# A change to a kernel

A Trainium2 kernel in raw Bass. Each change is traced through the code before it is run; then its result is given, and at the end why.

## The inputs

From the reference program:

~~~python
D_MODEL = 2048
BATCH = 1
SEQ = 256
DEPTH = 2
CHUNK = 64
N_META = 16
Q_BLOCK = 128
N_MIXERS = 2
RMS_EPS = 1e-6
DA_HEADS = 8
DA_HEAD_DIM = D_MODEL // (2 * DA_HEADS)
DA_V_DIM = 2 * DA_HEAD_DIM
ROPE_THETA = 500000.0
ROPE_DIM = DA_HEAD_DIM // 4
POOL_WINDOWS = (2, 4, 8, 16)
POOL_GROUPS = len(POOL_WINDOWS)
POOL_GROUP_DIM = D_MODEL // POOL_GROUPS
N_ATTN_LAYERS = (DEPTH + 1) // 2
N_POOL_LAYERS = DEPTH // 2
DEPTH_2 = 1
PLE_DIM = 256
NORM_EPS = 1e-6
RW_HEADS = 16
RW_HEAD_DIM = 64
RW_WIDTH = RW_HEADS * RW_HEAD_DIM
RW_DECAY_LORA = 64
RW_A_LORA = 64
RW_GATE_LORA = 160
RW_GN_EPS = 64e-5
RW_COLS = 3 * RW_WIDTH + RW_DECAY_LORA + RW_A_LORA + RW_GATE_LORA
RW_SPLITS = (RW_WIDTH, 2 * RW_WIDTH, 3 * RW_WIDTH, 3 * RW_WIDTH + RW_DECAY_LORA, 3 * RW_WIDTH + RW_DECAY_LORA + RW_A_LORA)
MLA_HEADS = 8
MLA_Q_RANK = 512
MLA_KV_RANK = 512
MLA_NOPE = 128
MLA_ROPE = 64
MLA_V = 128
MLA_COLS = MLA_Q_RANK + MLA_KV_RANK + MLA_ROPE
ROPE_BASE = 10000.0
D_FF = 5632
def setup_inputs(seed=0):
    out = dict(first_inputs(seed))
    for name, value in second_inputs(seed + 1).items():
        if name != "x":
            out[name + "_2"] = value
    return out
def setup_inputs(seed=0):
    import zlib
    import numpy as np
    out = dict(_drawn_inputs(seed))
    spreads = {}
    factors = {'pre_mix_norm_2': 2.904,
     'rw_w2_2': 8.0,
     'rw_k_k_2': 7.636,
     'rw_lnx_w_2': 35.959,
     'rw_lnx_b_2': 36.711,
     'mla_q_norm_2': 8.0,
     'mla_kv_norm_2': 8.0,
     'post_mix_norm_2': 5.35,
     'pre_ffn_norm_2': 4.68,
     'conv_b_2': 4.758,
     'post_ffn_norm_2': 22.845,
     'ple_norm_2': 30.396}
    for name, (base, spread) in spreads.items():
        noise = np.random.default_rng([zlib.crc32(name.encode()), seed]).standard_normal(out[name].shape)
        drawn = base * np.exp(spread * noise) if base else spread * noise
        out[name] = __import__('jax').numpy.asarray(drawn.astype(out[name].dtype))
    for name, factor in factors.items():
        out[name] = (out[name] * factor).astype(out[name].dtype)
    return out
~~~

## The kernel

This version passes the check below. Parts that the changes do not touch are left out, as marked.

~~~python
from contextlib import ExitStack
import math
import numpy as np
import concourse.bass as bass
from concourse import mybir
F32 = mybir.dt.float32
F32R = mybir.dt.float32r
I32 = mybir.dt.int32
ALU = mybir.AluOpType
ACT = mybir.ActivationFunctionType
AX = mybir.AxisListType
P = 128
D = 2048
META = 16
SEQ = 256
ROWS = META + SEQ
KT = D // P
# ... lines 18 to 22 left out
HEAD_V = 256
# ... lines 24 to 27 left out
RW_N = 64
# ... lines 29 to 32 left out
MLA_SCALE = 192 ** -0.5
# ... lines 34 to 43 left out
PARAMS_OF = [
    ("pre0", 16), ("pre1", 16), ("post0", 16), ("post1", 16), ("subln", 2), ("lam", 4), ("pool_scale", 16),
# ... lines 46 to 49 left out
PARAM, N_PARAMS = {}, 0
# ... lines 51 to 53 left out
CONSTS_OF = [("ident", 128), ("ones", 128), ("head_ones", 128)]
CONSTS_FIRST = [("rope_cos", ROWS), ("rope_sin", ROWS)]
CONSTS_RW = [("before", 64), ("upto", 64), ("after", 64), ("eye", 64), ("level0_t", 64)] + [
    (f"level{n}", 64) for n in range(6)] + [("head_sel", 40), ("centre", 128)]
def columns(table):
    at, n = {}, 0
    for name, count in table:
        at[name] = (n, n + count)
        n += count
    return at, n
def stage_consts():
    def fill(table, parts):
        at, n = columns(table)
# ... lines 67 to 72 left out
    base = fill(CONSTS_OF, {"ident": np.eye(P), "ones": np.ones((P, P)), "head_ones": head})
# ... lines 74 to 79 left out
    parts = {"before": i < t, "upto": i <= t, "after": i > t, "eye": i == t}
# ... lines 81 to 87 left out
def at(value, i, step):
    return value if i is None else i * step + value
class Steps:
    def __init__(self, engine, sem):
        self.engine, self.sem, self.n, self.turn, self.per = engine, sem, 0, None, 0
# ... lines 93 to 104 left out
class Chip:
    def __init__(self, nc, ctx):
# ... lines 107 to 111 left out
        self.xa = [self.sb(ctx, f"xa_{x}", [P, KT, ROWS], F32R) for x in ("hi", "lo")]
# ... lines 113 to 117 left out
        self.ps = ctx.enter_context(nc.psum_tensor("banks", [P, 8, 512], F32))
# ... lines 119 to 125 left out
    def const(self, name):
        a, b = columns(CONSTS_OF)[0][name]
        return self.consts[:, a:b]
    def param(self, name, k, rows=P):
        return self.params[0:rows, PARAM[name] + k:PARAM[name] + k + 1]
def wide(table, n):
    return table.unsqueeze(1).to_broadcast([P, n, table.shape[1]])
# ... lines 133 to 147 left out
def products(c, pe, n, x, tiles, outs, cols, first, last, i=None, step=0, ready=None, each=False, before=None, halves=(0, 1), used=True, single=None):
    w_hi, w_lo = c.w_hi[n % RAW], c.w_lo[n % RAW]
    x_hi, x_lo = x
    for half in halves:
        pe.wait_ge(c.sem("lo_done"), at(2 * n + half + 1, i, 2 * step))
        pair = tiles[2 * half:2 * half + 2]
        if single and half == 0:
            (k, tile), pair = pair[0], pair[1:]
            pe.wait_ge(c.sem("x_hi_ready"), KT * single + 1)
            for j, out in outs:
                a = slice(j * P, j * P + P)
                pe.matmul(out, w_hi[:, k, a], x_hi[:, tile, cols], start=True, stop=False)
                pe.matmul(out, w_lo[:, k, a], x_hi[:, tile, cols], start=False, stop=False)
            pe.wait_ge(c.sem("x_one"), single)
            for j, out in outs:
                pe.matmul(out, w_hi[:, k, j * P:j * P + P], x_lo[:, tile, cols], start=False, stop=False)
        if ready is not None:
            pe.wait_ge(c.sem("x_ready"), ready + half + 1)
        for j, out in outs:
            if before and j in before and half == halves[0]:
                before[j]()
            for k, tile in pair:
                a = slice(j * P, j * P + P)
                begin, end = first and k == tiles[0][0], last and k == tiles[-1][0]
                pe.matmul(out, w_hi[:, k, a], x_hi[:, tile, cols], start=begin, stop=False)
                pe.matmul(out, w_hi[:, k, a], x_lo[:, tile, cols], start=False, stop=False)
                done = pe.matmul(out, w_lo[:, k, a], x_hi[:, tile, cols], start=False, stop=end)
            if each and half and j < 3:
                done.then_inc(c.sem("tile_done"), 1)
    if used:
        done.then_inc(c.sem("slot_used"), 1)
def banks(c, half, length):
    return [(j, c.ps[:, 4 * half + j, 0:length]) for j in range(4)]
# ... lines 181 to 202 left out
def kept_products(c, pe, tiles):
    for _ in range(tiles):
# ... lines 205 to 213 left out
        pe.matmul(out, w_hi, c.xa[0][:, k, BOTH], start=k == 0, stop=False)
        pe.matmul(out, w_hi, c.xa[1][:, k, BOTH], start=False, stop=False)
        m = pe.matmul(out, w_lo, c.xa[0][:, k, BOTH], start=False, stop=k == KT - 1)
# ... lines 217 to 219 left out
def kept_take(c, dve, t, g):
# ... lines 221 to 223 left out
    dve.tensor_tensor(c.h[:, g, 0:SEQ], c.ps[:, 6 + g % 2, 0:SEQ], t["rs"][:, BOTH], ALU.mult).then_inc(c.sem("gate_kept"), 1)
def sum_squares(c, pe, acc, bank, cols, ready, value, done):
    pe.wait_ge(ready, value)
    n = cols.stop - cols.start
    for j in range(4):
        m = pe.matmul(c.ps[:, bank, 0:n], c.const("ones"), acc[:, j, cols], start=j == 0, stop=j == 3)
    m.then_inc(done, 1)
def root(c, act, bank, out, cols, ready, value, done, width=D, eps="eps", at=0):
    act.wait_ge(ready, value)
    act.activation(out[:, cols], c.ps[:, bank, at:at + cols.stop - cols.start], ACT.Sqrt,
                   bias=c.eps[eps], scale=1.0 / width).then_inc(done, 1)
def begin_dve(c, dve, st, cols, g_pre):
    def low(q):
        for k in range(2 * q, 2 * q + 2):
            dve.wait_ge(c.sem("x_hi_ready"), k + 1)
            m = dve.scalar_tensor_tensor(out=c.xa[1][:, k, cols], in0=c.h[:, k, cols], scalar=c.param(g_pre, k),
                                         in1=c.xa[0][:, k, cols].bitcast(F32), op0=ALU.mult, op1=ALU.subtract)
# ... lines 241 to 254 left out
def begin_act(c, act, cols, g_pre):
    def operand(kg):
        act.wait_ge(c.sem(f"h_in{kg}"), 16)
        for q in range(2 * kg, 2 * kg + 2):
            for k in range(2 * q, 2 * q + 2):
                act.activation(c.xa[0][:, k, cols], c.h[:, k, cols], ACT.Copy, scale=c.param(g_pre, k)).then_inc(c.sem("x_hi_ready"), 1)
# ... lines 261 to 263 left out
    act.copy(c.small[:, 4:5], c.eps["eps"])
# ... lines 265 to 282 left out
def boundary_dve(c, dve, st, t, b, norm, cols, g_pre, between, gained=None):
    dve.wait_ge(c.sem("root_done"), norm + 1)
    st.did(dve.reciprocal(t["rs"][:, cols], t["sd"][:, cols]))
    done = PAIRS * (b - 1)
    def scaled(q):
# ... lines 288 to 290 left out
        dve.tensor_tensor(yq, yq, wide(t["rs"][:, cols], 2), ALU.mult).then_inc(c.sem("y_scaled"), 1)
    def scaled_one(k):
        if gained is not None:
            dve.wait_ge(c.sem("y_gained"), gained + k + 1)
        return dve.tensor_tensor(c.y[:, k, cols], c.y[:, k, cols], t["rs"][:, cols], ALU.mult)
    def updated_one(k, done_by):
        dve.tensor_tensor(c.h[:, k, cols], c.h[:, k, cols], c.y[:, k, cols], ALU.add).then_inc(c.sem(done_by), 1)
    def low_one(k, done_by):
        dve.wait_ge(c.sem("x_hi_ready"), KT * b + k + 1)
        if g_pre is None:
            m = dve.tensor_tensor(c.xa[1][:, k, cols], c.h[:, k, cols], c.xa[0][:, k, cols].bitcast(F32), ALU.subtract)
        else:
            m = dve.scalar_tensor_tensor(out=c.xa[1][:, k, cols], in0=c.h[:, k, cols], scalar=c.param(g_pre, k),
                                         in1=c.xa[0][:, k, cols].bitcast(F32), op0=ALU.mult, op1=ALU.subtract)
# ... lines 305 to 310 left out
    def low(q):
        if g_pre is None:
            pair = slice(2 * q, 2 * q + 2)
            dve.wait_ge(c.sem("x_hi_ready"), KT * b + 2 * q + 2)
            dve.tensor_tensor(c.xa[1][:, pair, cols], c.h[:, pair, cols], c.xa[0][:, pair, cols].bitcast(F32),
# ... lines 316 to 346 left out
def boundary_act(c, act, b, cols, g_pre, between):
    for q in range(PAIRS):
        for k in range(2 * q, 2 * q + 2):
# ... lines 350 to 353 left out
            if g_pre is None:
                m = act.copy(c.xa[0][:, k, cols], c.h[:, k, cols])
            else:
                m = act.activation(c.xa[0][:, k, cols], c.h[:, k, cols], ACT.Copy, scale=c.param(g_pre, k))
# ... lines 358 to 367 left out
def h_sums_pe(c, pe, cols, squares):
    pe.wait_ge(c.sem("squares_ready"), squares)
    for bank, a, part in spare(cols):
        m = pe.matmul(c.ps[:, bank, a:a + part.stop - part.start], c.const("ones"), c.y[:, 0, part], start=True, stop=True)
    m.then_inc(c.sem("stats_done"), 1)
def pre_root_act(c, act, t, norm, cols):
    act.wait_ge(c.sem("stats_done"), norm + 1)
    for bank, a, part in spare(cols):
        m = act.activation(t["sd"][:, part], c.ps[:, bank, a:a + part.stop - part.start], ACT.Sqrt, bias=c.eps["eps"], scale=1.0 / D)
    m.then_inc(c.sem("root_done"), 1)
def pre_root_dve(c, dve, st, t, norm, cols):
    dve.wait_ge(c.sem("root_done"), norm + 1)
    st.did(dve.reciprocal(t["rs"][:, cols], t["sd"][:, cols]))
# ... lines 381 to 384 left out
def first_two_pe(c, pe, n0, x, b, cols, squares, chunks):
    keep_busy(c, pe, 8, c.consts, 1)
    for slot, m in enumerate(FIRST_TWO):
# ... lines 388 to 390 left out
        outs, part = chunks[half]
        products(c, pe, n0 + slot, x, [(k, 4 * s + k) for k in range(4)], outs, part, s == 0, s == 3,
                 ready=None if half else x_before(b) + 2 * s, single=b if m == 0 else None)
Y_SQUARED, Y_ADDED = 7, 4
def y_sums_begin_pe(c, pe, t, base, cols, bank, a):
    pe.wait_ge(c.sem("y_added"), Y_ADDED * (base // 4) + (3 if base == 12 else 4))
    for j in range(2 if base == 12 else 1):
        pe.matmul(c.ps[:, bank, a:a + cols.stop - cols.start], c.const("ones"), t["acc"][:, j, cols], start=j == 0, stop=False)
def y_sums_end_pe(c, pe, t, base, cols, bank, a):
    for j in range(4):
        pe.wait_ge(c.sem("y_squared"), Y_SQUARED * (base // 4) + 3 + j + 1)
        m = pe.matmul(c.ps[:, bank, a:a + cols.stop - cols.start], c.const("ones"), t["sq"][:, j, cols], start=False, stop=j == 3)
    m.then_inc(c.sem("stats_done"), 1)
def y_stage_pe(c, pe, t, n0, x, cols, base, wait_x=None, ready=None, second=None, chunks=range(4)):
    for chunk in chunks:
        if chunk == 1 and second:
            second()
        if chunk >= 2:
            pe.wait_ge(c.sem("y_taken"), base + chunk - 1)
        for s in range(4):
# ... lines 411 to 415 left out
            products(c, pe, n0 + 4 * chunk + s, x, [(k, 4 * s + k) for k in range(4)],
                     banks(c, chunk % 2, cols.stop - cols.start), cols, s == 0, s == 3,
                     ready=None if ready is None or chunk else ready + 2 * s, each=chunk == s == 3,
                     single=ready // PAIRS if ready is not None and chunk == s == 0 else None)
    y_sums_end_pe(c, pe, t, base, cols, 0, 0)
def gained(c, act, chunk, j, cols, g_post, src):
    k = 4 * chunk + j
    return act.activation(c.y[:, k, cols], src, ACT.Copy, scale=c.param(g_post, k))
def sqrt_table(c, act):
    act.activation(c.small[:, 5:6], c.small[:, 4:5], ACT.Sqrt)
def y_take_act(c, act, chunk, done, cols, base, t, g_post):
    n, half = cols.stop - cols.start, 4 * (chunk % 2)
    bank = lambda j: c.ps[:, half + j, 0:n]
# ... lines 429 to 463 left out
def y_stage_split(c, split, take, n0, begun=2, first=4):
    for m in range(begun, 18):
# ... lines 466 to 469 left out
        elif m == first + 1:
            take(0, n0 + first)
        elif m % 4 == 1 and m > 5:
            take((m - 5) // 4, n0 + m - 1)
BLOCKS = [(0, 0, 16, 16), (1, 0, 64, 80), (1, 64, 128, 144), (2, 0, 64, 208), (2, 64, 128, 272)]
QUERIES = [(0, 16), (16, 144), (144, 272)]
# ... lines 476 to 481 stand in the diff
    def part(kg):
        ks = slice(4 * kg, 4 * kg + 4)
        sp.dma_start(c.h[:, ks], a["h0"][:, ks]).then_inc(c.sem(f"h_in{kg}"), 16)
    slot(0)
    sp.dma_start(c.params[:], a["params"]).then_inc(c.sem("params_in"), 16)
    part(0)
    part(1)
    slot(1)
    part(2)
    part(3)
# ... lines 492 to 495 left out
def attn_pe(c, t, pe):
    ps, S = c.ps, c.sem
# ... lines 498 to 503 left out
    def out_slot(slot, s, half, js, **how):
        pe.wait_ge(S("z_lo_ready"), 2 * s + 2)
        outs = banks(c, half, ROWS)
        products(c, pe, FIRST_SLOT["attn_out"] + slot, c.xb, [(k, 4 * s + k) for k in range(4)], [outs[j] for j in js],
                 slice(0, ROWS), s == 0, False, **how)
    G_FIRST = (2, 3, 0, 1)
    def values():
        for j in range(2):
            for kb, (a, b) in enumerate(SEEN_BY):
                m = pe.matmul(ps[:, 6 + j, a:b], t["vn"][:, kb, j * P:j * P + P], t["at"][:, kb, a:b],
                              start=kb == 0, stop=kb == 2)
        m.then_inc(S("values_done"), 1)
# ... lines 516 to 531 stand in the diff
                tiles = [(k, 4 * s + k) for k in range(4)]
                if h == 0 and s == 3:
                    products(c, pe, 3, c.xa, tiles, outs, slice(0, ROWS), False, False, ready=6, halves=(0,), used=False)
                    begin_sums()
# ... lines 536 to 546 stand in the diff
            scores(h)
        if old:
            if not cur:
                w("at_ready", h - 1)
# ... lines 551 to 560 stand in the diff
        if h > HEADS:
            out_slot(3, 0, 1, (0, 1), used=False)
            w("o_ready", h - 1)
            out_slot(3, 0, 1, (2,), used=False)
        if old:
            if cur:
# ... lines 567 to 569 left out
            for j in range(tiles):
                m = pe.matmul(ps[:, 5 if cur else 7, 0:ROWS], c.const("ones"), t["osq"][:, j, :], start=j == 0, stop=j == tiles - 1)
# ... lines 572 to 576 left out
            w("oroot_done", h - 1)
            out_slot(3, 0, 1, (3,))
            out_slot(4, 1, 1, (3,))
        if cur:
            w("a_ready", h)
            if old:
# ... lines 583 to 588 stand in the diff
            pe.transpose(ps[:, 7, 0:128], a[:, 1, P:2 * P], idt)
# ... lines 590 to 597 stand in the diff
            out_slot(2, 2, 0, (2, 3), halves=(1,))
    head(0, None, True, False, False)
    head(1, None, True, True, False)
    with pe.Fori(0, HEADS - 2) as i:
        head(2, i, True, True, True)
    head(HEADS, None, False, True, True)
    head(HEADS + 1, None, False, False, True)
def attn_act(c, t, act):
    ps, S = c.ps, c.sem
    begin_act(c, act, slice(0, ROWS), "pre0")
    def head(h, i, proj, cur, old):
        n = 8 * h
        w = lambda sem, v: act.wait_ge(S(sem), at(v, i, 1))
        sp = lambda s: split_hi(c, act, n + s, i, 8)
        if proj:
            if h:
                sp(2)
# ... lines 615 to 621 stand in the diff
            sp(2)
        if cur:
            if h == 1:
                act.wait_ge(S("lam_steps"), 3)
                act.activation(t["lam"][:, 2:4], t["lam"][:, 6:8], ACT.Exp).then_inc(S("lam_steps"), 1)
            w("negmax_ready", h)
            if old:
                w("a_ready", h - 1)
            for comp in range(2):
                if comp and proj:
                    sp(6)
                for q, a, b, keys in BLOCKS:
                    s = SCORES_AT[q]
                    m = act.activation(t["p"][a:b, comp, q, 0:keys], ps[a:b, 4 + comp, s:s + keys], ACT.Exp,
                                       bias=t["st"][a:b, 6 + 3 * comp + q:7 + 3 * comp + q], scale=SCALE,
# ... lines 637 to 649 left out
        if old:
            w("osum_done", h - 1)
            act.activation(t["so"][:], ps[:, 5 if cur else 7, 0:ROWS], ACT.Sqrt, bias=c.eps["eps"],
                           scale=1.0 / HEAD_V).then_inc(S("oroot_done"), 1)
# ... lines 654 to 660 left out
        if proj:
            if not cur:
                sp(9)
            w("g_ready", h + 1)
            g = c.y[:, bass.ds(at(2 * h, i, 2), 2), :]
            act.activation(g, g, ACT.Silu).then_inc(S("gate_ready"), 1)
        if old:
            w("z_ready", h - 1)
            act.copy(c.xb[0][:, bass.ds(at(2 * h - 4, i, 2), 2), :], t["o"][:]).then_inc(S("z_hi_ready"), 1)
# ... lines 670 to 675 left out
def attn_pool(c, t, pool, st):
    S = c.sem
# ... lines 678 to 680 left out
    pool.memset(t["vt"][:], 0.0)
    pool.memset(t["st"][:, 12:18], 1.0)
    pool.memset(t["st"][:, 0:12], 0.0).then_inc(S("zeros"), 1)
def attn_dve(c, t, dve, st):
    ps, S = c.ps, c.sem
# ... lines 686 to 689 left out
    lam = c.params[:, PARAM["lam"]:PARAM["lam"] + 4].rearrange("p (a b) -> p a b", b=2)
    dve.tensor_tensor(t["lam"][:, 0:2], lam[:, :, 0], lam[:, :, 1], ALU.mult).then_inc(S("lam_steps"), 1)
# ... lines 692 to 701 left out
        q = t["qk"][0:32, j:j + 2, :]
        dve.tensor_tensor(t["osq"][0:32], q, wide32(cos, 2), ALU.mult)
        st.did(dve.stream_shuffle(t["rot"][0:32], q, swap))
        st.did(dve.tensor_tensor(t["rot"][0:32], t["rot"][0:32], wide32(sin, 2), ALU.mult))
        return dve.tensor_tensor(q, t["osq"][0:32], t["rot"][0:32], ALU.add)
    def head(h, i, proj, cur, old):
# ... lines 708 to 713 stand in the diff
                sp(3)
            sp(4)
            if h == 0:
# ... lines 717 to 723 stand in the diff
            dve.tensor_tensor(t["qk"][:], ps[:, 0:4, 0:ROWS], wide(t["rs"][:], 4), ALU.mult).then_inc(S("keys_taken"), 1)
            w("keys_taken", h + 1)
            sp(5)
        elif cur:
            sp(2)
            w("scores_done", h)
# ... lines 730 to 748 left out
        if cur:
            if h == 1:
                dve.wait_ge(S("lam_steps"), 4)
                st.did(dve.scalar_tensor_tensor(out=t["lam"][:, 4:5], in0=t["lam"][:, 2:3], scalar=LAM_INIT,
                                                in1=t["lam"][:, 3:4], op0=ALU.add, op1=ALU.subtract))
            w("probs_ready", h)
            st.did(dve.reciprocal(t["st"][:, 18:24], t["st"][:, 12:18]))
            st.did(dve.tensor_scalar(t["st"][:, 21:24], t["st"][:, 21:24], t["lam"][:, 4:5], None, ALU.mult))
# ... lines 757 to 761 left out
                                             in1=t["p"][:, 1, q, :], op0=ALU.mult, op1=ALU.subtract)
            m.then_inc(S("a_ready"), 1)
        if proj:
            sp(8)
            if old:
                dve.wait_ge(S("osq_ready"), at(2 * (h - 1) - 1, i, 2))
                dve.tensor_tensor(t["osq"][:, 0, :], t["osq"][:, 0, :], t["osq"][:, 1, :], ALU.add).then_inc(S("osq_ready"), 1)
# ... lines 769 to 782 stand in the diff
            dve.tensor_copy(t["vn"][:, 0:2, :], ps[:, 4, :].rearrange("p (b n) -> p b n", b=2)).then_inc(S("vn_ready"), 1)
        if old:
            w("oroot_done", h - 1)
            st.did(dve.reciprocal(t["ro"][:], t["so"][:]))
            w("o_ready", h - 1)
            st.did(dve.tensor_tensor(t["o"][:], t["o"][:], wide(t["ro"][:], 2), ALU.mult))
            w("gate_ready", h - 1)
            for j in range(2):
                m = dve.scalar_tensor_tensor(out=t["o"][:, j, :], in0=t["o"][:, j, :], scalar=t["gain"][:, j:j + 1],
                                             in1=c.y[:, bass.ds(at(2 * h - 4 + j, i, 2), 1), :].rearrange("p a r -> p (a r)"),
# ... lines 793 to 796 left out
            zs = bass.ds(at(2 * h - 4, i, 2), 2)
# ... lines 798 to 809 left out
def mid_pe(c, t, pe):
    S = c.sem
# ... lines 812 to 815 left out
    products(c, pe, n0 + 5, c.xb, t4(3), banks(c, 0, ROWS), R, False, True)
    products(c, pe, n0 + 6, c.xb, t4(2), banks(c, 1, ROWS), R, False, False)
    products(c, pe, n0 + 7, c.xb, t4(3), banks(c, 1, ROWS), R, False, True)
    y_stage_pe(c, pe, t, n0, c.xb, R, 0, chunks=(2, 3))
    n0 = FIRST_SLOT["pool_in"]
    first_two_pe(c, pe, n0, c.xa, 1, R, 2, [(banks(c, g, ROWS - POOL_FROM[g]), slice(POOL_FROM[g], ROWS)) for g in range(2)])
    def chunk(n, half, free, cols, i=None):
        pe.wait_ge(S("pool_in_taken"), at(free, i, 2))
        for s in range(4):
            products(c, pe, n + s, c.xa, [(k, 4 * s + k) for k in range(4)], banks(c, half, cols.stop - cols.start), cols,
# ... lines 826 to 831 left out
    for g in range(4):
        pe.wait_ge(S("pool_in_taken" if g < 2 else "pooled_done"), 7 + g if g < 2 else g - 1)
        pe.wait_ge(S("mixed_ready"), g + 1)
        products(c, pe, FIRST_SLOT["pool_group"] + g, c.xb, [(k, 4 * g + k) for k in range(4)],
                 banks(c, g % 2, SEQ), BOTH, True, True)
    n0 = FIRST_SLOT["pool_out"]
    pe.wait_ge(S("pooled_done"), 3)
    y_stage_pe(c, pe, t, n0, c.xa, BOTH, 4, lambda s: pe.wait_ge(S("pooled_ready"), s + 1))
MIXED_AT = {8: 0, 11: 1, 15: 2, 20: 3}
POOL_FROM = [ROWS - SEQ - width for width in POOL_WINDOWS]
def mid_act(c, t, act):
    S = c.sem
# ... lines 844 to 846 left out
    root(c, act, 0, t["sd"], R, S("stats_done"), 2, S("root_done"))
# ... lines 848 to 868 left out
    for g in range(4):
        split_hi(c, act, n0 + 34 + g)
        act.wait_ge(S("pooled_done"), g + 1)
        act.copy(c.xa[0][:, 4 * g:4 * g + 4, BOTH], t["tmp"][:, :, BOTH]).then_inc(S("pooled_hi"), 1)
    n0 = FIRST_SLOT["pool_out"]
    y_stage_split(c, lambda n: split_hi(c, act, n), lambda chunk, n: y_take_act(c, act, chunk, n, BOTH, 4, t, "post1"), n0)
    root(c, act, 0, t["sd"], BOTH, S("stats_done"), 4, S("root_done"))
# ... lines 876 to 878 left out
    S = c.sem
# ... lines 880 to 896 left out
def mid_dve(c, t, dve, st):
    S, ps = c.sem, c.ps
# ... lines 899 to 907 left out
    for m in range(4, 34):
# ... lines 909 to 913 left out
        if m % 4 == 1 and m > 5 or m == 6:
# ... lines 915 to 920 left out
            dve.tensor_tensor(out, ps[:, 4 * (chunk % 2):4 * (chunk % 2) + 4, 0:cols.stop - cols.start], wide(t["rs"][:, cols], 4),
# ... lines 922 to 931 left out
    for g in range(4):
# ... lines 933 to 942 left out
        dve.tensor_tensor(c.xa[1][:, 4 * g:4 * g + 4, BOTH], t["tmp"][:, :, BOTH], c.xa[0][:, 4 * g:4 * g + 4, BOTH].bitcast(F32),
# ... lines 944 to 952 left out
def angles_begin_dve(c, t, dve, st):
# ... lines 954 to 960 left out
    for part in parts:
        st.did(dve.scalar_tensor_tensor(out=x[:], in0=turns[:], scalar=-part, in1=x[:], op0=ALU.mult, op1=ALU.add))
# ... lines 963 to 969 left out
def shifted(c, dve, st, t, half, tiles, mu, mu_at, out, taken, split=None, behind=None):
    z = t["zp"]
    dve.memset(z[:, :, 0:1], 0.0)
    turn = c.turns[taken] = c.turns.get(taken, 0) + 1
    dve.tensor_tensor(z[:, 0:tiles, 1:257], c.ps[:, 4 * half:4 * half + tiles, 0:SEQ], wide(t["rs"][:, BOTH], tiles),
# ... lines 975 to 993 left out
def norm_back(c, pe, t, src, count):
    pe.wait_ge(c.sem("norm_inverted"), count)
    for j in range(4):
        for p in range(2):
            spread = c.const("ident")[0:32, 2 * j + p:2 * j + p + 1].to_broadcast([32, 64])
# ... lines 999 to 1001 left out
def rw_pe(c, t, pe):
    ps, S = c.ps, c.sem
    first_two_pe(c, pe, FIRST_SLOT["rw_down"], c.xa, 2, BOTH, 3, [(banks(c, 0, SEQ)[:3], BOTH), (banks(c, 1, SEQ), BOTH)])
    t4 = lambda s: [(k, 4 * s + k) for k in range(4)]
    ones = c.const("head_ones")
    at_, cuts = [slice(0, 64), slice(64, 128)], [slice(64 * x, 64 * x + 64) for x in range(CHUNKS)]
    def head_sums(src, bank, done):
        for j in range(4):
            m = pe.matmul(ps[:, bank + j // 2, 256 * (j % 2):256 * (j % 2) + 256], ones, src[:, j, :], start=True, stop=True)
        m.then_inc(S(done), 1)
    for b in range(2):
# ... lines 1013 to 1015 left out
        for s in range(4 if b else 0):
            products(c, pe, n + s, c.xa, t4(s), banks(c, 1, SEQ), BOTH, s == 0, s == 3)
# ... lines 1018 to 1037 left out
        for s in range(4):
            if s == 1:
                products(c, pe, n + 6, c.xa, t4(1), banks(c, 1, SEQ), BOTH, False, False, halves=(0,), used=False)
# ... lines 1041 to 1044 left out
                products(c, pe, n + 6, c.xa, t4(1), banks(c, 1, SEQ), BOTH, False, False, halves=(1,))
                continue
            products(c, pe, n + 5 + s, c.xa, t4(s), banks(c, 1, SEQ), BOTH, s == 0, s == 3)
# ... lines 1048 to 1051 left out
        for s in range(4):
            products(c, pe, n + 10 + s, c.xa, t4(s), banks(c, 1, SEQ), BOTH, s == 0, s == 3)
# ... lines 1054 to 1110 left out
        for src, base in ((t["bt"], 0), (t["kt"], 2), (t["v"], 4)):
            for j in range(4):
                for cc in range(2):
                    out = ps[:, base + j // 2, 128 * (2 * (j % 2) + cc):128 * (2 * (j % 2) + cc) + 128]
                    part = src[:, j, 128 * cc:128 * cc + 128]
                    if base == 4:
                        m = pe.matmul(out, part, mask_of(t, "centre"), start=True, stop=True)
                    else:
                        m = pe.transpose(out, part, c.const("ident"))
# ... lines 1120 to 1165 left out
def rw_act(c, t, act):
    ps, S = c.ps, c.sem
# ... lines 1168 to 1182 left out
    for b in range(2):
# ... lines 1184 to 1190 left out
        for bank, out, name in ((0, t["w"], "w0"), (2, t["a"], "a0")):
            for j in range(4):
                m = act.activation(out[:, j, :], ps[:, bank + j // 2, 256 * (j % 2):256 * (j % 2) + 256], ACT.Sigmoid,
                                   bias=c.param(name, 4 * b + j))
# ... lines 1195 to 1198 left out
        for j in range(4):
            act.activation(t["bon"][:, j, :], t["k"][:, j, :], ACT.Square, scale=c.param("k_k", 4 * b + j))
        for j in range(4):
            m = act.activation(t["kk"][:, j, :], t["k"][:, j, :], ACT.Copy, scale=c.param("k_k", 4 * b + j))
# ... lines 1203 to 1205 left out
        act.activation(t["bon"][0:32, 0, :], ps[0:32, 2, 0:SEQ], ACT.Sqrt).then_inc(S("kk_rooted"), 1)
# ... lines 1207 to 1209 left out
        act.activation(t["w"][:], t["w"][:], ACT.Exp, scale=-DECAY)
        act.activation(t["cs"][:], t["tt4"], ACT.Exp, scale=-DECAY).then_inc(S("act_step"), 1)
        act.wait_ge(S("act_step"), b + 2)
        act.activation(t["tt4"], t["tt4"], ACT.Exp, scale=DECAY).then_inc(S("exps_ready"), 1)
# ... lines 1214 to 1251 left out
def rw_root(c, t, act, b):
    act.wait_ge(c.sem("vars_done"), b + 1)
    act.activation(t["sq"][0:32, 0, :], c.ps[0:32, 2, 0:SEQ], ACT.Sqrt, bias=c.eps["rw"][0:32],
                   scale=1.0 / RW_N).then_inc(c.sem("vars_rooted"), 1)
def rw_pool(c, t, pool, st, a):
    S = c.sem
    pool.wait_ge(S("stats_done"), 5)
# ... lines 1259 to 1266 left out
    for b in range(2):
# ... lines 1268 to 1282 left out
        for level in range(1, 6):
# ... lines 1284 to 1286 left out
            pool.tensor_tensor(t["lm"][:], t["ll"][:], wide(mask, 16), ALU.mult).then_inc(S("masked_ready"), 1)
def rw_dve(c, t, dve, st):
    ps, S = c.ps, c.sem
    n = FIRST_SLOT["rw_down"]
    masks, _ = columns(CONSTS_RW)
    mask = lambda name, k=16: wide(t["masks"][:, masks[name][0]:masks[name][1]], k)
# ... lines 1293 to 1297 left out
    dve.wait_ge(S("root_done"), 5)
    st.did(dve.reciprocal(t["rs"][:, BOTH], t["sd"][:, BOTH]))
# ... lines 1300 to 1315 left out
    for b in range(2):
# ... lines 1317 to 1376 left out
        dve.tensor_tensor(t["la"][:], gram(2, 0), mask("before"), ALU.mult)
# ... lines 1378 to 1380 left out
        for level in range(1, 6):
# ... lines 1382 to 1392 left out
            elif level < 4:
# ... lines 1394 to 1456 left out
def mla_pe(c, t, rw, pe):
    ps, S = c.ps, c.sem
    n = FIRST_SLOT["mla_in"]
    low_bank = lambda x: ps[:, 4 - 4 * x, SEQ:2 * SEQ]
    def low_sums(x):
        pe.wait_ge(S("low_squared"), x + 2)
        tiles = 4 if x else 1
        for j in range(tiles):
            m = pe.matmul(low_bank(x), c.const("ones"), t["sq4"][:, j, :], start=j == 0, stop=j == tiles - 1)
        m.then_inc(S("low_summed"), 1)
    for x in range(2):
# ... lines 1468 to 1471 left out
        for s in range(4):
            products(c, pe, n + 4 * x + s, c.xa, [(k, 4 * s + k) for k in range(4)], banks(c, 1 - x, SEQ), BOTH, s == 0, s == 3)
# ... lines 1474 to 1481 left out
    for x in range(7):
        if x == 0:
            pe.wait_ge(S("low_rooted"), 1)
        elif x == 1:
# ... lines 1486 to 1490 left out
        outs = banks(c, (x + 1) % 2, SEQ)
        products(c, pe, n + x, c.xb, [(k, (8 if x < 3 else 12) + k) for k in range(4)], outs[1:] + outs[:1], BOTH, True, True,
                 before={0: lambda: pe.wait_ge(S("low_rooted"), 2)} if x == 1 else None)
    def v_turned(x):
        pe.wait_ge(S("up_taken"), x + 1)
        for j in range(4):
            for kb in range(2):
                m = pe.transpose(ps[:, V_BANK[x] + kb, P * j:P * j + P], t["vt4"][:, j, P * kb:P * kb + P], c.const("ident"))
        m.then_inc(S("v_turned"), 1)
    def scores(h):
        e, bank = h % 2, h % 2
# ... lines 1502 to 1507 left out
    def turned(h):
        bank = 2 + h % 2
        pe.wait_ge(S("mla_probs"), h + 1)
        pe.transpose(ps[:, bank, 0:P], t["pm"][:, h % 2, 0, 0:P], c.const("ident"))
        pe.transpose(ps[:, bank, P:2 * P], t["pm"][:, h % 2, 1, 0:P], c.const("ident"))
        pe.transpose(ps[:, bank, 2 * P:3 * P], t["pm"][:, h % 2, 1, P:2 * P], c.const("ident")).then_inc(S("mla_turned"), 1)
# ... lines 1514 to 1537 left out
def mla_act(c, t, rw, act):
    ps, S = c.ps, c.sem
    n = FIRST_SLOT["mla_in"]
    def low_root(x):
        act.wait_ge(S("low_summed"), x + 1)
        act.activation(t["low_rs"][:, x, :], ps[:, 4 - 4 * x, SEQ:2 * SEQ], ACT.Sqrt, bias=c.eps["eps"], scale=1.0 / 512).then_inc(S("low_rooted"), 1)
    for m in range(2, 10):
# ... lines 1545 to 1550 left out
        if m in (5, 9):
# ... lines 1552 to 1556 left out
            for j in range(4):
                m_ = act.activation(c.xb[0][:, 8 + 4 * x + j, BOTH], t["low"][:, 4 * x + j, :], ACT.Copy,
                                    scale=c.param(("q_norm", "kv_norm")[x], j))
# ... lines 1560 to 1582 left out
    def exps(h):
# ... lines 1584 to 1586 left out
        for i, (b, a, z, keys) in enumerate(MLA_BLOCKS):
            m = act.activation(t["pm"][a:z, h % 2, b, 0:keys], ps[a:z, h % 2, SEQ * b:SEQ * b + keys], ACT.Exp,
                               bias=t["ms"][a:z, h % 2, 2 + b:3 + b], scale=MLA_SCALE, accum_out=t["ms"][a:z, h % 2, 4 + b:5 + b])
# ... lines 1590 to 1612 left out
def mla_dve(c, t, rw, dve, st):
    ps, S = c.ps, c.sem
# ... lines 1615 to 1624 left out
    for m in range(5, 10):
        if m in (5, 9):
# ... lines 1627 to 1630 left out
            dve.tensor_tensor(t["low"][:, 4 * x:4 * x + 4, :], ps[:, 4 * (1 - x):4 * (1 - x) + 4, 0:SEQ], wide(t["rs"][:, BOTH], 4),
# ... lines 1632 to 1647 left out
    for x in range(7):
# ... lines 1649 to 1654 left out
        dve.tensor_tensor(outs[x], ps[:, half:half + 4, 0:SEQ], wide(t["low_rs"][:, x // 3 if x < 6 else 1, :], 4),
# ... lines 1656 to 1665 left out
        if x == 3:
            dve.tensor_tensor(t["vt4"][:], t["vt4"][:], wide(t["sin2"][:], 4), ALU.mult)
            st.did(dve.tensor_tensor(t["qp"][:], t["qp"][:], wide(t["cos2"][:], 4), ALU.mult))
# ... lines 1669 to 1711 left out
def mix_pe(c, t, pe):
    S = c.sem
    n = FIRST_SLOT["mix"]
    t4 = lambda s: [(k, 4 * s + k) for k in range(4)]
    def chunk(number, n, x, tiles):
        if number >= 2:
            pe.wait_ge(S("mix_taken"), number - 1)
        for s, ks in enumerate(tiles):
            products(c, pe, n + s, x, ks, banks(c, number % 2, SEQ), BOTH, s == 0, s == len(tiles) - 1)
# ... lines 1721 to 1727 left out
    for k in range(2, 4):
        first = n + 8 + 12 * (k - 2)
        for x in range(2):
            chunk(4 * k - 4 + x, first + 4 * x, c.xa, [t4(s) for s in range(4)])
# ... lines 1732 to 1735 left out
    y_stage_pe(c, pe, t, n, c.xa, BOTH, 8, lambda s: pe.wait_ge(S("mix_ready"), s + 1))
MIX_TAKES = {5: 0, 9: 1, 11: 2, 13: 3}
def mix_act(c, t, act):
    S = c.sem
    n = FIRST_SLOT["mix"]
    def operand(kg):
        ks = slice(4 * kg, 4 * kg + 4)
        act.wait_ge(S("mixed"), kg + 1)
        act.copy(c.xa[0][:, ks, BOTH], c.y[:, ks, 0:SEQ]).then_inc(S("mix_hi"), 1)
# ... lines 1745 to 1769 left out
    root(c, act, 0, t["sd"], BOTH, S("stats_done"), 6, S("root_done"))
    split_hi(c, act, n + 18)
    boundary_act(c, act, 3, BOTH, "pre_ffn", {1: lambda: split_hi(c, act, FIRST_SLOT["ffn"] + 3)})
def mix_dve(c, t, dve, st):
    S, ps = c.sem, c.ps
    n = FIRST_SLOT["mix"]
    def operand(kg):
        ks = slice(4 * kg, 4 * kg + 4)
        dve.wait_ge(S("mix_hi"), kg + 1)
        dve.tensor_tensor(c.xa[1][:, ks, BOTH], c.y[:, ks, 0:SEQ], c.xa[0][:, ks, BOTH].bitcast(F32),
# ... lines 1780 to 1796 left out
    for k in range(2, 4):
        first = n + 8 + 12 * (k - 2)
        gates = [t["gates"][x][:] for x in range(2)]
        for m in range(2, 14):
# ... lines 1801 to 1803 left out
            if m in MIX_TAKES:
                x = MIX_TAKES[m]
                number = 4 * k - 4 + x
                if x < 2:
                    dve.wait_ge(S("slot_used"), first + m - 1)
                    dve.tensor_tensor(gates[x], ps[:, 4 * (x % 2):4 * (x % 2) + 4, 0:SEQ], wide(t["rs"][:, BOTH], 4),
# ... lines 1810 to 1819 left out
def ffn_pe(c, t, pe):
    S = c.sem
    n = FIRST_SLOT["ffn"]
    t4 = lambda s: [(k, 4 * s + k) for k in range(4)]
    first_two_pe(c, pe, n, c.xa, 3, BOTH, 4, [(banks(c, half, SEQ), BOTH) for half in range(2)])
    def down(n, x, operand, cols, i=None, each=False):
        products(c, pe, n + x, operand, [(k, k) for k in range(4)], banks(c, x % 2, SEQ), cols, True, True, i, 12, each=each)
    with pe.Fori(0, FF_STEPS - 1) as i:
        for x in range(2):
# ... lines 1829 to 1834 left out
            for s in range(4):
                products(c, pe, n + 8 + 4 * x + s, c.xa, t4(s), banks(c, x, SEQ), BOTH, s == 0, s == 3, i, 12)
# ... lines 1837 to 1843 left out
    def ple(half):
# ... lines 1845 to 1847 left out
        for chunk in range(2):
            if half == 0:
                pe.wait_ge(S("down_taken"), 4 * (FF_STEPS - 1) + 1 + chunk)
            elif chunk:
# ... lines 1852 to 1864 left out
    for x in range(4):
        pe.wait_ge(S("e_taken" if x < 2 else "y_taken"), x + 1 if x < 2 else 12 + x - 1)
        down(n, x, c.xa, BOTH, each=x == 3)
# ... lines 1868 to 1871 left out
    def gate(slot, chunk, s, which=None):
        n = FIRST_SLOT["ple_gate"] + slot
        w_hi, w_lo = c.w_hi[n % RAW], c.w_lo[n % RAW]
        x_hi = lambda k, tile: c.xa[0][:, 4 * s + k, META + P * tile:META + P * tile + P]
        x_lo = lambda k, tile: c.xa[1][:, 4 * s + k, META + P * tile:META + P * tile + P]
# ... lines 1877 to 1879 left out
        def tile_products(part, ks):
            out, tile, cols = part
# ... lines 1882 to 1889 left out
        for half in range(2):
# ... lines 1891 to 1903 left out
            for part in parts:
                m = tile_products(part, ks)
# ... lines 1906 to 1910 left out
    pe.wait_ge(S("root_done"), 8)
# ... lines 1912 to 1916 left out
    def turned(tile):
        for x in range(4):
            pe.wait_ge(S("ple_gated"), (1, 2, 2, 3, 3, 4, 5, 6)[4 * tile + x])
            for k in range(4):
                out = c.ps[:, H_BANK[4 * tile + x], P * k:P * k + P]
                turn = c.h[:, 4 * x + k, META + P * tile:META + P * tile + P]
                if (tile, x) in BY_DIAGONAL:
                    m = pe.matmul(out, turn, c.const("ident"), start=k == 0, stop=False)
# ... lines 1925 to 1958 left out
    at = {"sum": 34, "root": 36, "rs": 38}[what] + tile
# ... lines 1960 to 1963 left out
def ffn_act(c, t, act):
    S = c.sem
    n = FIRST_SLOT["ffn"]
    def scaled(x, f, i):
# ... lines 1968 to 1970 left out
        for j in range(4):
            tile = 44 * x + 4 * f + j
            m = act.activation(t["conv"][x][:, j, :], t["up"][x][:, j, 2:], ACT.Identity,
                               bias=conv_param(c, 3, tile, i), scale=conv_param(c, 2, tile, i))
# ... lines 1975 to 2005 left out
    act.copy(c.xa[0][:, 0:4, BOTH], t["ff"][:]).then_inc(S("ff_hi"), 1)
# ... lines 2007 to 2062 left out
    def rooted(tile):
        act.wait_ge(S("squares_ready"), 5 + tile)
        act.activation(row_norm(c, "root", tile), row_norm(c, "sum", tile), ACT.Sqrt, bias=c.eps["eps"],
                       scale=1.0 / D).then_inc(S("root_done"), 1)
# ... lines 2067 to 2093 left out
def ffn_pool(c, t, pool, st, a):
    S = c.sem
    pool.wait_ge(S("stats_done"), 7)
# ... lines 2097 to 2104 left out
def ffn_dve(c, t, dve, st):
    S, ps = c.sem, c.ps
    n = FIRST_SLOT["ffn"]
    out = lambda x: ps[:, 4 * (x % 2):4 * (x % 2) + 4, 0:SEQ]
    def taken(x, f, i, done):
        dve.wait_ge(S("slot_used"), done)
        dve.tensor_tensor(t["up"][x][:, :, 2:], out(x), wide(t["rs"][:, BOTH], 4), ALU.mult).then_inc(S("up_out_taken"), 1)
# ... lines 2112 to 2174 left out
    dve.tensor_tensor(c.xa[1][:, 0:4, BOTH], t["ff"][:], c.xa[0][:, 0:4, BOTH].bitcast(F32), ALU.subtract).then_inc(S("ff_ready"), 1)
# ... lines 2176 to 2202 left out
    def squared_last():
        part = y[:, 1, last_part(1)]
# ... lines 2205 to 2209 left out
    def reciprocal(tile):
        dve.wait_ge(S("root_done"), 9 + tile)
        st.did(dve.reciprocal(row_norm(c, "rs", tile), row_norm(c, "root", tile)))
    def row_out(tile, x):
        dve.wait_ge(S("turned"), HEADS + 4 * tile + x + 1)
        dve.scalar_tensor_tensor(out=y[:, tile, of_chunk(x)], in0=e[:, tile, of_chunk(x)], scalar=row_norm(c, "rs", tile),
                                 in1=ps[:, H_BANK[4 * tile + x], :], op0=ALU.mult, op1=ALU.add).then_inc(S("h_ready"), 1)
# ... lines 2217 to 2247 left out
    dve.tensor_scalar(diagonal(t), c.const("ident"), row_norm(c, "rs", 1), None, ALU.mult).then_inc(S("squares_ready"), 1)
# ... lines 2249 to 2259 left out
def program(nc, a):
    with ExitStack() as ctx:
        c = Chip(nc, ctx)
        c.turns, c.kept = {}, 0
        c.eps = {"eps": c.small[:, 0:1], "rw": c.small[:, 1:2]}
# ... lines 2265 to 2292 left out
        with ExitStack() as second:
# ... lines 2294 to 2318 left out
            late = place(second, [(f"late_{n}", [P, 4, ROWS]) for n in ("acc", "sq", "tmp")])
            late = {n: late[f"late_{n}"] for n in ("acc", "sq", "tmp")}
# ... lines 2321 to 2344 left out
        S = c.sem
# ... lines 2346 to 2401 left out
        for part in parts:
# ... lines 2403 to 2459 left out
    for half, part in enumerate(e.transpose(2, 1, 0, 3, 4).reshape(2, P, 4, SLOT_N)):
# ... lines 2461 to 2511 left out
~~~

## The check

Each version is built for the chip and then run in the instruction-level simulator with its race detector on. The run must end, and the outputs must be finite and agree with the reference within bounds. A version can fail by a data race, a semaphore race, a deadlock, NaN or inf, wrong values, a read of memory that it has not written, or a refusal by the build. The simulator fills memory that was never written with NaN and refuses most reads of bytes that still belong to an earlier tile.

## Change 1, to the kernel above

~~~diff
--- before.py
+++ after.py
@@ -476,6 +476,7 @@
 SCORES_AT = [0, 16, 160]
 SEEN_BY = [(0, 272), (80, 272), (208, 272)]
 SCALE = 128 ** -0.5
+HALF_ROWS = ROWS // 2
 def begin_load(c, t, sp, a):
     def slot(n):
         sp.dma_start(c.raw[n][:], a["weights"][n]).then_inc(c.raw_full[n], 16)
@@ -516,16 +517,22 @@
     def begin_sums():
         pe.wait_ge(S("consts_in"), 32)
         pe.wait_ge(S("squares_ready"), 1)
-        for j in range(2):
-            m = pe.matmul(ps[:, 7, 0:ROWS], c.const("ones"), c.y[:, j, :], start=j == 0, stop=j == 1)
+        for part in range(2):
+            for j in range(2):
+                m = pe.matmul(ps[:, 6 + part, ROWS:ROWS + HALF_ROWS], c.const("ones"), c.y[:, j, HALF_ROWS * part:HALF_ROWS * (part + 1)],
+                              start=j == 0, stop=j == 1)
         m.then_inc(S("stats_done"), 1)
         pe.wait_ge(S("lam_steps"), 1)
-        pe.matmul(ps[:, 4, 0:2], c.const("ones"), t["lam"][:, 0:2], start=True, stop=True).then_inc(S("lam_steps"), 1)
+        pe.matmul(ps[:, 7, ROWS + HALF_ROWS:ROWS + HALF_ROWS + 2], c.const("ones"), t["lam"][:, 0:2], start=True, stop=True).then_inc(S("lam_steps"), 1)
     def head(h, i, proj, cur, old):
         s0 = 8 * h
         w = lambda sem, v: pe.wait_ge(S(sem), at(v, i, 1))
-        if h:
-            free = {2: lambda: w("g_ready", h), 0: lambda: w("values_out_taken", h)}
+        free = {2: lambda: w("g_ready", h), 0: lambda: w("values_out_taken", h)} if h > 1 else None
+        second = banks(c, 1 if h == 0 else 0, ROWS)
+        if h == 1:
+            second = [(j, ps[:, 4 + j, 0:ROWS]) for j in (2, 3)] + second[0:2]
+        late = {0: {2: lambda: pe.wait_ge(S("root_done"), 1), 3: lambda: pe.wait_ge(S("lam_steps"), 3)},
+                1: {0: lambda: pe.wait_ge(S("keys_taken"), 2)}}.get(h)
         if proj:
             for s in range(4):
                 outs = [banks(c, 0, ROWS)[j] for j in G_FIRST]
@@ -536,11 +543,13 @@
                     products(c, pe, 3, c.xa, tiles, outs, slice(0, ROWS), False, True, ready=6, halves=(1,))
                     continue
                 products(c, pe, s0 + s, c.xa, tiles, outs,
-                         slice(0, ROWS), s == 0, s == 3, i, 8, ready=None if h else 2 * s, before=free if h and s == 0 else None)
+                         slice(0, ROWS), s == 0, s == 3, i, 8, ready=None if h else 2 * s, before=free if s == 0 else None)
         if h == HEADS:
             out_slot(0, 0, 0, G_FIRST, before=free)
         if cur:
             w("qk_ready", h)
+            if h == 1:
+                pe.wait_ge(S("values_out_taken"), 1)
             if old:
                 w("at_ready", h - 1)
                 w("vn_ready", h - 1)
@@ -551,10 +560,13 @@
                 w("vn_ready", h - 1)
             values()
         if proj:
-            w("keys_taken", h + 1)
+            if h == 1:
+                pe.wait_ge(S("g_ready"), 1)
+            elif h:
+                w("keys_taken", h + 1)
             for s in range(4):
-                products(c, pe, s0 + 4 + s, c.xa, [(k, 4 * s + k) for k in range(4)], banks(c, 0, ROWS),
-                         slice(0, ROWS), s == 0, s == 3, i, 8)
+                products(c, pe, s0 + 4 + s, c.xa, [(k, 4 * s + k) for k in range(4)], second, slice(0, ROWS), s == 0, s == 3, i, 8,
+                         before=late if s == 0 else None)
         if h == HEADS:
             out_slot(1, 1, 0, range(4))
             out_slot(2, 2, 0, range(4), halves=(0,), used=False)
@@ -583,6 +595,11 @@
                 w("o_ready", h - 1)
             idt = c.const("ident")
             a = t["a"].rearrange("p (t k) -> p t k", t=3)
+            for j in range(2):
+                pe.transpose(ps[:, 4, j * P:j * P + P], t["vt"][:, j, 0:P], idt)
+                pe.transpose(ps[:, 4, 256 + j * P:384 + j * P], t["vt"][:, j, P:2 * P], idt)
+            if h == 1:
+                pe.wait_ge(S("g_ready"), 2)
             pe.transpose(ps[:, 6, 16:144], a[:, 1, 0:P], idt)
             pe.transpose(ps[:, 6, 0:16], a[0:16, 0, 0:P], idt[0:16, 0:16])
             pe.transpose(ps[:, 6, 144:272], a[:, 2, 0:P], idt)
@@ -590,8 +607,6 @@
             pe.transpose(ps[:, 7, 128:256], a[:, 2, P:2 * P], idt)
             pe.transpose(ps[:, 6, 272:400], a[:, 2, 2 * P:3 * P], idt)
             for j in range(2):
-                pe.transpose(ps[:, 4, j * P:j * P + P], t["vt"][:, j, 0:P], idt)
-                pe.transpose(ps[:, 4, 256 + j * P:384 + j * P], t["vt"][:, j, P:2 * P], idt)
                 m = pe.transpose(ps[:, 7, 256 + j * P:384 + j * P], t["vt"][:, j, 2 * P:3 * P], idt)
             m.then_inc(S("turned"), 1)
         if h == HEADS:
@@ -615,7 +630,9 @@
                 sp(3)
             sp(4)
         if h == 0:
-            root(c, act, 7, t["sd"], slice(0, ROWS), S("stats_done"), 1, S("root_done"))
+            act.wait_ge(S("stats_done"), 1)
+            act.activation(t["sd"].rearrange("p (a r) -> p a r", a=2), ps[:, 6:8, ROWS:ROWS + HALF_ROWS], ACT.Sqrt, bias=c.eps["eps"],
+                           scale=1.0 / D).then_inc(S("root_done"), 1)
         if proj:
             sp(5)
         if h == HEADS:
@@ -708,6 +725,7 @@
         n = 8 * h
         w = lambda sem, v: dve.wait_ge(S(sem), at(v, i, 1))
         sp = lambda s: split_lo(c, dve, n + s, i, 8)
+        g_at, v_at = 6 if h < 2 else 2, 0 if h else 4
         if proj:
             if h:
                 sp(2)
@@ -717,7 +735,7 @@
                 dve.wait_ge(S("root_done"), 1)
                 st.did(dve.reciprocal(t["rs"][:], t["sd"][:]))
                 dve.wait_ge(S("lam_steps"), 2)
-                dve.tensor_copy(t["lam"][:, 6:8], ps[:, 4, 0:2]).then_inc(S("lam_steps"), 1)
+                dve.tensor_copy(t["lam"][:, 6:8], ps[:, 7, ROWS + HALF_ROWS:ROWS + HALF_ROWS + 2]).then_inc(S("lam_steps"), 1)
             dve.wait_ge(S("slot_used"), at(n + 4, i, 8))
             if cur:
                 w("scores_done", h)
@@ -769,14 +787,14 @@
             dve.wait_ge(S("slot_used"), at(n + 8, i, 8))
             if h == 0:
                 dve.wait_ge(S("zeros"), 1)
-            dve.tensor_tensor(c.y[:, bass.ds(at(2 * h, i, 2), 2), :], ps[:, 2:4, 0:ROWS], wide(t["rs"][:], 2),
+            dve.tensor_tensor(c.y[:, bass.ds(at(2 * h, i, 2), 2), :], ps[:, g_at:g_at + 2, 0:ROWS], wide(t["rs"][:], 2),
                               ALU.mult).then_inc(S("g_ready"), 1)
         if h == HEADS:
             sp(3)
         if cur:
             w("turned", h)
         if proj:
-            dve.tensor_tensor(t["vt"][:, :, 0:ROWS], ps[:, 0:2, 0:ROWS], wide(t["rs"][:], 2),
+            dve.tensor_tensor(t["vt"][:, :, 0:ROWS], ps[:, v_at:v_at + 2, 0:ROWS], wide(t["rs"][:], 2),
                               ALU.mult).then_inc(S("values_out_taken"), 1)
             sp(9)
         if cur:
~~~

### Trace

1. The diff, hunk by hunk.
 - `HALF_ROWS = 136` is new.
 - `begin_sums`: the sums move from bank 7, columns 0:272, to banks 6 and 7, columns 272:408. The lambda product moves from bank 4, columns 0:2, to bank 7, columns 408:410.
 - `head` in `attn_pe`: `free` applies only for h > 1. `second` puts the second projection in banks 4-7 for h = 0, in banks 6, 7, 0, 1 for h = 1, and in banks 0-3 otherwise. `late` holds waits on `root_done`, `lam_steps` and `keys_taken`.
 - Scores: at h = 1 a wait `values_out_taken >= 1` is added.
 - Second projection: at h = 0 the `keys_taken` wait goes; at h = 1 it becomes `g_ready >= 1` plus the `late` wait.
 - Turning: the bank 4 transposes of `vt` move earlier, and h = 1 gains `g_ready >= 2`.
 - ACT: the root reads `ps[:, 6:8, 272:408]`.
 - DVE: `g_at`, `v_at` and the lambda copy address change.

2. Shapes and operands. 272 + 136 = 408, and 408 + 2 = 410, below 512, so every product stays in one bank. The ACT operand is 128 x 2 x 136, and `t["sd"]` split as `(a r)` with a = 2 gives 2 x 136, in the same row order as the two parts. ACT and DVE may read PSUM. Each bank has its own group with `start=j == 0`, so no group clears another open one.

3. Do the takes find the right banks? At h = 0, `second` is j 0..3 in banks 4..7; `v_at` = 4 and `g_at` = 6. At h = 1, j = 2, 3 lie in banks 6, 7 and j = 0, 1 in banks 0, 1; `g_at` = 6 and `v_at` = 0. From h = 2 on, g is in 2:4 and v in 0:2. All match.

4. h = 0, second projection without `keys_taken`. Banks 4-7 do not meet the keys in banks 0-3. Before j = 2 (bank 6) PE waits `root_done >= 1`, and before j = 3 (bank 7) `lam_steps >= 3`. Can this hang? `root_done` needs only `stats_done` from slot 3, already issued. `lam_steps` 3 comes from the DVE copy, after `root_done` and `lam_steps` 2. DVE has run `sp(4)` ahead of those waits, so slot 4 has its weights. No cycle appears.

5. h = 1, first projection into banks 2, 3, 0, 1 with `free` None. Were the h = 0 keys read? DVE runs `w("keys_taken", h + 1)` and then `sp(5)`. PE passed `lo_done` for slot 5 in h = 0, which implies the read of `ps[:, 0:4, 0:ROWS]` is complete. Closed through that chain.

6. h = 1, scores into banks 4 and 5. Bank 4:6 was last read by the v take of h = 0; the new `pe.wait_ge(S("values_out_taken"), 1)` covers it. The same wait also orders the write of `vt` before the transposes. Closed.

7. h = 1, second projection. `g_ready >= 1` means that banks 6:8 were read. Before j = 0 in bank 0, `keys_taken >= 2` is awaited. DVE reaches that at `slot_used >= 12` and `scores_done`, both earlier on PE, so there is no cycle. Bank 1 follows bank 0 in PE order.

8. h = 1, turning. PE waits `a_ready`, transposes `vt` into bank 4, whose scores ACT finished reading before the probabilities were used, and then waits `g_ready >= 2`. DVE increments `a_ready` first, then waits `slot_used >= 16`, takes g, and only afterwards waits `turned`. The second projection precedes the turning on PE, so 16 is reached. Banks 6 and 7 are read before the transposes overwrite them. Closed.

9. Middle trip, h = 2, and the end. `free` gives `g_ready >= 2` for bank 2 and `values_out_taken >= 2` for bank 0. `keys_taken >= 3` precedes the second projection. The earlier bank 4 transposes still follow `a_ready` and the previous `vn_ready`. At h = 8 `free` serves `out_slot` as before. Closed.

10. Back to `begin_sums`, taken line by line for who touches bank 7.
 - PE: `m.then_inc(S("stats_done"), 1)` on the last sum in bank 7.
 - PE: `pe.wait_ge(S("lam_steps"), 1)`, satisfied by the early DVE product of the lambda parameters.
 - PE: `pe.matmul(ps[:, 7, ROWS + HALF_ROWS:...], ...)` writes bank 7, columns 408:410, all partitions.
 - ACT: `act.wait_ge(S("stats_done"), 1)`, then the Sqrt over `ps[:, 6:8, 272:408]`, reading bank 7 on all partitions.
 Is the lambda write ordered against the Sqrt? It comes after the increment that releases ACT. ACT waits on nothing the lambda product increments (that is `lam_steps` 2, awaited by DVE), and PE does not wait `root_done` before it. `root_done` is awaited only later, before j = 2 of slot 4. So neither order is enforced.

11. Do disjoint columns excuse it? The Trainium skill's page on PSUM says that two different engines on the same bank and 32-partition quadrant at once collide even at different addresses, with a TensorE write against a ScalarE read among the measured pairs, and that guarding must go by bank and quadrant. Columns 272:408 and 408:410 share bank 7 in all four quadrants. Before the change the lambda product was in bank 4 and the sums in bank 7, so the pair did not exist. The new `late` waits at h = 0 guard the same kind of column-disjoint use, but start only after the lambda product.

12. DVE's lambda copy from bank 7 follows `root_done` and `lam_steps` 2, so it meets neither ACT nor PE; the next write to bank 7 waits for `lam_steps` 3. This neighbour closes.

13. Weighing. The slot, bank and semaphore rotation over heads 0, 1 and 2 closes everywhere. One pair stays open: the PE lambda product and the ACT Sqrt in bank 7, released almost together by `stats_done`. It arises in head 0, before anything else could fail. Columns are disjoint, so values need not change; what remains uncertain is whether the two-column product slips past before ACT starts and whether the check goes by order or by overlap in time. The forecast is a PSUM bank conflict.

Verdict before the run: it fails with a data race (chance of passing: 30 in 100).

### Result

The version failed with a data race.

~~~text
PsumBankConflict: PSUM bank conflict (core 0): Activation READ(banks) and the earlier PE WRITE(banks) both use PSUM bank 7, partitions 0-31, and nothing orders them: the earlier instruction is PE instruction #173 and engine Activation is only synchronized with PE instructions through #172.
Prior Instruction I-411 :  PE Matmult wait:S[lam_steps]>=1 out=[dt.float32@banks_set+3992:[[4096, 128], [1, 2]]] in=[dt.float32@lam_sb_set:[[8, 128], [1, 2]], dt.float32@consts_sb_set+128:[[384, 128], [1, 128]]] start_tensor_calc=True stop_tensor_calc=True tile_size=(128, 128) tile_position=(0, 0)  update:S[lam_steps]++1
Current Instruction I-14105 : ACT Activation wait:S[stats_done]>=1 out=[dt.float32@so_sb_set:[[272, 128], [1, 272]]] in=[dt.float32@banks_set+3344:[[4096, 128], [512, 2], [1, 136]], dt.float32@small_sb_set:[[64, 128], [1, 1]], 0.00048828125, 0] func=ActivationFunctionType.Sqrt  update:S[root_done]++1
~~~

## Trying a fix

Step 10 found this fault: PE #173 is the lambda product, at bank 7 columns 408:410, while Activation, released by `stats_done`, is synchronized only through #172, the last sum. The product must precede the increment on #172; issuing it ahead of the sums supplies that.

~~~diff
--- before.py
+++ after.py
@@ -517,4 +517,6 @@
     def begin_sums():
         pe.wait_ge(S("consts_in"), 32)
+        pe.wait_ge(S("lam_steps"), 1)
+        pe.matmul(ps[:, 7, ROWS + HALF_ROWS:ROWS + HALF_ROWS + 2], c.const("ones"), t["lam"][:, 0:2], start=True, stop=True).then_inc(S("lam_steps"), 1)
         pe.wait_ge(S("squares_ready"), 1)
         for part in range(2):
@@ -523,6 +525,4 @@
                               start=j == 0, stop=j == 1)
         m.then_inc(S("stats_done"), 1)
-        pe.wait_ge(S("lam_steps"), 1)
-        pe.matmul(ps[:, 7, ROWS + HALF_ROWS:ROWS + HALF_ROWS + 2], c.const("ones"), t["lam"][:, 0:2], start=True, stop=True).then_inc(S("lam_steps"), 1)
     def head(h, i, proj, cur, old):
         s0 = 8 * h
~~~

The last sum now follows the lambda product on PE, so `stats_done` covers both writes before the Sqrt. The sums' `start=True` in bank 7 clears bits but not the finished lambda data. DVE still copies only after `root_done`, which also covers the sums. The earlier `lam_steps` wait needs only the early DVE product, so a deadlock is unlikely. The remaining risk is a fault in the bank rotation that this first conflict hid. Chance of passing: 86 in 100.

The patched version passed the check.

The run confirms that the patch ends the conflict and that the hunks pass together; it was not run on a chip. It cures the fault. The sums now wait for `lam_steps` 1. That this wait is harmless rested partly on left-out lines of `attn_dve` and `attn_pe`. The try's "must precede the increment on #172" is too strict: the product may also come after the Sqrt, by a wait for `root_done` 1 before it in its old position. That form was not run, and whether ACT can reach its Sqrt while PE waits there, in the middle of slot 3, rests on the left-out body of `split_hi`.

## Why change 1 failed

The deciding rule is on the Trainium skill's PSUM page: two engines conflict by bank and partition quadrant, not by address. Before the change the lambda product went to bank 4, away from the Sqrt's bank 7.

By the TensorE page matmuls complete in program order, so in the patched version the increment on the last sum covers the lambda write.

A chip could be harmed: the PSUM page measured a TensorE write against a ScalarE read of one bank and quadrant, at disjoint columns too, as `PSUM_COLLISION` with wrong data read. Whether these two short accesses overlap was not run.

The trace in hindsight. The forecast was right. Steps 10 and 11 decided it. The result settles step 13's doubt about the check: it objects because "nothing orders them", without needing an overlap in time. Step 13's "values need not change" does not follow from disjoint columns on a chip, where a colliding read can return wrong data at disjoint columns too. Step 13's "released almost together by `stats_done`" holds for ACT only: as step 10 shows, the lambda product waits on `lam_steps` and on PE's own order.

Step 4's "DVE has run `sp(4)` ahead of those waits" can be read in the printed lines and the diff, where `sp(4)` stands under `if proj:` before the waits of `if h == 0:`; that slot 4 then has its weights rests on the body of `split_lo`, which is left out. Step 8's claim that ACT had finished reading the scores in bank 4 also leans on left-out increments. The patched version bears both out only as far as the simulator goes.

To carry over. When a PSUM product moves into a bank that another engine reads, check that each write into the bank is ordered against each read that shares a partition quadrant with it, even where the columns are disjoint. Either the reader waits for an increment that covers the write, or the write waits until the read is done.
